# A change to a kernel

A Trainium2 kernel in raw Bass. Each change is traced through the code before it is run; then its result is given, and at the end why.

## The inputs

From the reference program:

~~~python
D_MODEL = 1024
BATCH = 1
SEQ = 256
DEPTH = 2
N_MEM = 256
N_MIXERS = 2
D_MIX = D_MODEL
ML_HEADS = 4
ML_HEAD_DIM = 192
ML_WIDTH = ML_HEADS * ML_HEAD_DIM
ML_CHUNK = 64
RG_WIDTH = 768
RG_BLOCKS = 8
RG_BLOCK_DIM = RG_WIDTH // RG_BLOCKS
RG_CONV = 4
RG_C = 8.0
XA_HEADS = 4
XA_HEAD_DIM = 64
XA_WIDTH = XA_HEADS * XA_HEAD_DIM
PEER_HEADS = 8
PEER_KEYS = 128
PEER_EXPERTS = PEER_KEYS * PEER_KEYS
PEER_HALF = 128
PEER_QDIM = 2 * PEER_HALF
PEER_TOPK = 16
PEER_TOK_BLOCK = 128
DN_ALPHA = (2 * DEPTH) ** 0.25
DN_BETA = (8 * DEPTH) ** -0.25
LN_EPS = 1e-5
N_A = (DEPTH + 1) // 2
N_B = DEPTH // 2
ML_IN = 4 * ML_WIDTH + 2 * ML_HEADS + XA_WIDTH
RG_IN = 2 * RG_WIDTH + XA_WIDTH
A_PATTERNS = ((128, 1), (512, 4), (2048, 16))
A_GROUPS = 3
A_HEADS = 8
A_HEAD_DIM = 64
A_WIDTH = A_HEADS * A_HEAD_DIM
A_BLOCK = 128
M_HEADS = 16
M_Q_LORA = 256
M_KV_LORA = 128
M_NOPE = 64
M_ROPE = 32
M_V = 64
M_WIDTH = M_HEADS * M_V
ROPE_THETA = 10000.0
Q_BLOCK = 128
REL_BUCKETS = 32
def setup_inputs(seed=0):
    out = dict(first_inputs(seed))
    for name, value in second_inputs(seed + 1).items():
        if name != "x":
            out[name + "_2"] = value
    return out
def setup_inputs(seed=0):
    import zlib
    import numpy as np
    out = dict(_drawn_inputs(seed))
    spreads = {}
    factors = {'mlstm_norm_g': 8.0,
     'rglru_conv_b': 7.681,
     'rglru_b_a': 8.0,
     'rglru_b_x': 8.0,
     'ln1_b': 3.42,
     'peer_w_q': 7.468,
     'peer_subkeys': 7.425,
     'peer_u': 8.0,
     'peer_v': 7.449,
     'ln2_b': 3.536,
     'b_ada_2': 8.0,
     'norm_g_2': 8.0,
     'q_norm_g_2': 8.0,
     'kv_norm_g_2': 8.0,
     'rel_bias_2': 3.685,
     'final_norm_g_2': 5.678}
    for name, (base, spread) in spreads.items():
        noise = np.random.default_rng([zlib.crc32(name.encode()), seed]).standard_normal(out[name].shape)
        drawn = base * np.exp(spread * noise) if base else spread * noise
        out[name] = __import__('jax').numpy.asarray(drawn.astype(out[name].dtype))
    for name, factor in factors.items():
        out[name] = (out[name] * factor).astype(out[name].dtype)
    return out
~~~

## The kernel

This version passes the check below. Parts that the changes do not touch are left out, as marked.

~~~python
from contextlib import contextmanager
import concourse.bass as bass
import numpy as np
from concourse import mybir
F32 = mybir.dt.float32
I32 = mybir.dt.int32
U32 = mybir.dt.uint32
ALU = mybir.AluOpType
ACT = mybir.ActivationFunctionType
AX = mybir.AxisListType
P = 128
T = 256
NT = T // P
D = 1024
KD = D // P
# ... lines 16 to 27 left out
XA_H, XA_D = 4, 64
XA_W = XA_H * XA_D
PE_H, PE_K, PE_TOP = 8, 128, 16
EXPERTS = PE_K * PE_K
DA_G, DA_H, DA_D = 3, 8, 64
# ... lines 33 to 42 left out
RING = 3
SLOT = KD * 512
# ... lines 45 to 54 left out
        self.sem = nc.alloc_semaphore(name)
# ... lines 56 to 60 left out
class Chain:
    def __init__(self, eng, sem):
        self.eng, self.sem, self.base, self.steps = eng, sem, 0, 0
# ... lines 64 to 68 left out
    def loop(self, count, per_turn):
        before = self.base + self.steps
        with self.eng.Fori(0, count) as i:
            self.base, self.steps = before + i * per_turn, 0
            yield i
            assert self.steps == per_turn, self.steps
        self.base, self.steps = before + count * per_turn, 0
class Run:
    def __init__(self, first, count, cols, pieces, ktiles):
        self.first, self.count, self.cols, self.pieces, self.ktiles = first, count, cols, pieces, ktiles
class Weights:
# ... lines 80 to 83 left out
    def add(self, parts, col0, cols, count):
        ktiles = sum(p[3] for p in parts)
        pieces = []
        if len(parts) == 1:
            w, row0, rows, k = parts[0]
            if k == 1:
                h = rows // 2
                pieces = [(w, row0 + i * h, h, 1, 0, i * h) for i in range(2)]
            else:
                h = k // 2
                pieces = [(w, row0, rows, h, 0, 0), (w, row0 + h * rows, rows, k - h, h, 0)]
        else:
            at = 0
            for w, row0, rows, k in parts:
                pieces.append((w, row0, rows, k, at, 0))
                at += k
        run = Run(self.total, count, cols, [(*p, col0) for p in pieces], ktiles)
        self.runs.append(run)
        self.total += count
        return run
def groups(eng, run, body):
    n, end = run.first, run.first + run.count
    while n < end and (n % RING or n < RING):
        body(n, n - run.first, n % RING, n // RING)
        n += 1
    turns = (end - n) // RING
    if turns >= 2:
        with eng.Fori(0, turns) as i:
            for s in range(RING):
                body(n + i * RING + s, (n - run.first) + i * RING + s, s, n // RING + i)
        n += turns * RING
    while n < end:
        body(n, n - run.first, n % RING, n // RING)
        n += 1
def program(nc, a, out, probe=None):
# ... lines 119 to 129 left out
    psum = nc.alloc_psum_tensor("psum", [P, 8, 512], F32)
# ... lines 131 to 137 left out
    ring = sb([P, RING, SLOT], name="ring")
    x = sb([P, NT, D], name="x")
    xT = sb([P, KD, T], name="xT")
    memT = sb([P, KD, T], name="memT")
    phase_start = place[0]
    second_start = phase_start - KD * T * 4
    weights = Weights(ring)
    landed = [sig(f"weights_landed_{s}") for s in range(RING)]
    half_done = [sig("products_half_0"), sig("products_half_1")]
    bank_read = [[sig(f"bank_{s}_{half}_read") for half in range(2)] for s in range(RING)]
# ... lines 148 to 157 left out
    summed = sig("token_tile_summed")
# ... lines 159 to 173 left out
    dotted = sig("dots_with_u")
    coefs = sig("coefficients_ready")
    added = sig("rows_of_v_added")
    staged_q = sig("queries_staged")
    key_scores = sig("key_scores_ready")
    key_scores_read = sig("key_scores_read")
    topk_step = nc.alloc_semaphore("topk_step")
    dve_chain_sem = nc.alloc_semaphore("vector_step")
    act_chain_sem = nc.alloc_semaphore("scalar_step")
    pool_chain_sem = nc.alloc_semaphore("pool_step")
    stages = []
    def stage(**engines):
        stages.append(engines)
    chains = {}
    def bank(slot, half):
        return psum[:, 2 * slot + half, :]
    def product(pe, jobs):
        for run, kind, operand, blocks in jobs:
            def body(n, g, slot, turn, run=run, kind=kind, operand=operand, blocks=blocks):
                w = weights.view(slot, run.ktiles, run.cols)
                late = not isinstance(n, int) or n >= RING
                pe.wait_ge(landed[slot].sem, (turn + 1) * 32)
                for half in range(2):
                    if late:
                        pe.wait_ge(bank_read[slot][half].sem, turn)
                    if kind == "tokens":
                        for k in range(run.ktiles):
                            act = operand(k)
                            rows = act.shape[0]
                            last = pe.matmul(bank(slot, half)[:, 0:run.cols], act[:, half * P:(half + 1) * P],
                                             w[0:rows, k, :], start=(k == 0), stop=(k == run.ktiles - 1))
                    elif kind == "row":
                        c = run.cols // 2
                        for k in range(run.ktiles):
                            last = pe.matmul(bank(slot, half)[0:1, 0:c], operand(k), w[:, k, half * c:(half + 1) * c],
                                             start=(k == 0), stop=(k == run.ktiles - 1))
                    else:
                        for h, at, c0, width in blocks:
                            if h != half:
                                continue
                            for k in range(run.ktiles):
                                last = pe.matmul(bank(slot, half)[0:width, at:at + T], w[:, k, c0:c0 + width],
                                                 operand(k), start=(k == 0), stop=(k == run.ktiles - 1))
                    last.then_inc(half_done[half].sem, 1)
            groups(pe, run, body)
    def read_out(eng, half, run, fn):
        def body(n, g, slot, turn):
            eng.wait_ge(half_done[half].sem, n + 1)
            fn(g, bank(slot, half)).then_inc(bank_read[slot][half].sem, 1)
        groups(eng, run, body)
    def read_both(eng, run, fn):
        def body(n, g, slot, turn):
            for half in range(2):
                eng.wait_ge(half_done[half].sem, n + 1)
                fn(g, half, bank(slot, half)).then_inc(bank_read[slot][half].sem, 1)
        groups(eng, run, body)
    def at(g, width):
        return bass.ds(g * width, width)
    def transpose_stage(pairs):
        base, base_out = moved.claim(len(pairs)), moved_out.claim(len(pairs))
        def tensor(pe):
            for j, (src, dst) in enumerate(pairs):
# ... lines 236 to 238 left out
                for t in range(NT):
                    last = pe.transpose(psum[0:rows, j % 8, t * P:(t + 1) * P], src(t), ident[:, :])
                last.then_inc(moved.sem, 1)
        def vector(dve):
            for j, (src, dst) in enumerate(pairs):
                dve.wait_ge(moved.sem, base + j + 1)
                dve.tensor_copy(dst, psum[0:dst.shape[0], j % 8, 0:T]).then_inc(moved_out.sem, 1)
# ... lines 246 to 308 left out
    def attention_stage(steps, scale, soft, prob, prob_t, small):
        n = len(steps)
        s0, b0, e0, t0, c0, o0, w0 = (q.claim(n) for q in (scored, biased, exped, turned, copied, attended, normed))
        def bank_s(j):
            return psum[:, 2 * (j % 2):2 * (j % 2) + 2, :].rearrange("p a b -> p (a b)")
        def bank_t(j):
            return psum[:, 4:6, :].rearrange("p a b -> p (a b)")
        def tensor(pe):
            def scores(j):
                if j >= 2:
                    pe.wait_ge(biased.sem, b0 + j - 1)
                for c, q, k in steps[j]["scores"]:
                    last = pe.matmul(bank_s(j)[:, c:c + k.shape[1]], q, k, start=True, stop=True)
                last.then_inc(scored.sem, 1)
            scores(0)
            for j in range(n):
                if j + 1 < n:
                    scores(j + 1)
# ... lines 327 to 330 left out
                for c in range(w // P):
                    last = pe.transpose(bank_t(j)[:, c * P:(c + 1) * P], prob[:, j % 2, c * P:(c + 1) * P], ident[:, :])
                last.then_inc(turned.sem, 1)
# ... lines 334 to 336 left out
                for c, val in enumerate(steps[j]["values"]):
                    last = pe.matmul(psum[:, 6 + j % 2, 0:val.shape[1]], prob_t[:, j % 2, c * P:(c + 1) * P], val,
                                     start=(c == 0), stop=(c == w // P - 1))
                last.then_inc(attended.sem, 1)
        def vector(dve):
            v = chains["vector"]
            def finish(j):
# ... lines 344 to 346 left out
                steps[j]["write"](dve, psum[:, 6 + j % 2, :], small[:, 2, j % 2:j % 2 + 1]).then_inc(normed.sem, 1)
# ... lines 348 to 360 left out
        def scalar(act):
            def copy(j):
                w = steps[j]["width"]
                act.wait_ge(turned.sem, t0 + j + 1)
                if j >= 2:
                    act.wait_ge(attended.sem, o0 + j - 1)
                act.copy(prob_t[:, j % 2, 0:w], bank_t(j)[:, 0:w]).then_inc(copied.sem, 1)
            for j in range(n):
# ... lines 369 to 375 left out
                if j >= 1:
                    copy(j - 1)
            copy(n - 1)
# ... lines 379 to 402 left out
    transpose_stage([(lambda t, c=c: x[:, t, c * P:(c + 1) * P], xT[:, c, :]) for c in range(KD)]
                    + [(lambda t, c=c: mem_tok[:, t, c * P:(c + 1) * P], memT[:, c, :]) for c in range(KD)])
    def x_transposes():
        transpose_stage([(lambda t, c=c: x[:, t, c * P:(c + 1) * P], xT[:, c, :]) for c in range(KD)])
# ... lines 407 to 428 left out
    def cross_attention(layer, xqT, kmT, vm, mix):
# ... lines 430 to 432 left out
        for h in range(XA_H):
            lo = XA_D * (h % 2)
            for t in range(NT):
                steps.append(dict(
                    scores=[(0, xqT[lo:lo + XA_D, h // 2, t * P:(t + 1) * P], kmT[lo:lo + XA_D, h // 2, :])],
# ... lines 438 to 442 left out
    def kv_jobs(layer, kmT, vm):
        w = a["xattn_w_kv"][layer]
        rk = weights.add([(w, 0, P, KD)], 0, XA_W, 1)
        rv = weights.add([(w, 0, P, KD)], XA_W, XA_W, 1)
        mem_k = lambda k: memT[:, k, :]
        jobs = [(rk, "features", mem_k, [(0, 0, 0, P), (1, 0, P, P)]), (rv, "tokens", mem_k, None)]
        def scalar(act):
            read_out(act, 0, rk, lambda g, b: act.copy(kmT[:, 0, :], b[:, 0:T]))
            read_out(act, 0, rv, lambda g, b: act.copy(vm[:, 0, :], b[:, 0:XA_W]))
        def vector(dve):
            read_out(dve, 1, rk, lambda g, b: dve.tensor_copy(kmT[:, 1, :], b[:, 0:T]))
            read_out(dve, 1, rv, lambda g, b: dve.tensor_copy(vm[:, 1, :], b[:, 0:XA_W]))
        return jobs, scalar, vector
    def residual_product(parts, cols, operand):
        run = weights.add(parts, 0, cols, D // cols)
        def tensor(pe):
            product(pe, [(run, "tokens", operand, None)])
        def vector(dve):
            read_both(dve, run, lambda g, t, b: dve.scalar_tensor_tensor(
# ... lines 462 to 464 left out
    def mlstm_layer(layer):
        place[0] = phase_start
        w = a["mlstm_w_in"][layer // 2]
# ... lines 468 to 483 left out
        bg = a["mlstm_b_gates"][layer // 2]
        need, load = load_params([
            (bi[:, :], column(bg[0:ML_H], ML_H)), (bf[:, :], column(bg[ML_H:2 * ML_H], ML_H)),
            (normg[:, :], row(a["mlstm_norm_g"][layer // 2], P, ML_W)),
            (gain[:, :], row(a["ln1_g"][layer], P, D)), (shift[:, :], row(a["ln1_b"][layer], P, D))])
        qk = weights.add([(w, 0, P, KD)], 0, 384, 4)
        rv = weights.add([(w, 0, P, KD)], 2 * ML_W, 384, 2)
        ro = weights.add([(w, 0, P, KD)], 3 * ML_W, 384, 2)
        rg = weights.add([(w, 0, P, KD)], 4 * ML_W, 2 * ML_H + XA_W, 1)
        kvj, kv_act, kv_dve = kv_jobs(layer, kmT, vm)
        x_k = lambda k: xT[:, k, :]
        def tensor(pe):
            product(pe, [
                (qk, "features", x_k, [(0, 0, 0, 96), (0, T, 96, 96), (1, 0, 192, 96), (1, T, 288, 96)]),
                (rv, "tokens", x_k, None), (ro, "tokens", x_k, None),
                (rg, "features", x_k, [(0, 0, 0, ML_H), (0, T, ML_H, ML_H), (1, 0, 8, P), (1, T, 8 + P, P)])] + kvj)
        def two(b, rows):
            return b[0:rows, :].rearrange("p (a t) -> p a t", a=2)
        def scalar(act):
            load(act)
            read_out(act, 0, qk, lambda g, b: act.copy(qkT[:, bass.ds(g * 4, 2), :], two(b, 96)))
            read_out(act, 0, rv, lambda g, b: act.copy(vext[:, 0, bass.ds(g * 2, 2), 0:ML_D],
                                                       b[:, 0:384].rearrange("p (h d) -> p h d", h=2)))
            read_out(act, 0, ro, lambda g, b: act.activation(so[:, 0, at(g, 384)], b[:, 0:384], ACT.Sigmoid))
# ... lines 508 to 511 left out
            read_out(act, 0, rg, gates)
            kv_act(act)
        def vector(dve):
            read_out(dve, 1, qk, lambda g, b: dve.tensor_copy(qkT[:, bass.ds(g * 4 + 2, 2), :], two(b, 96)))
            read_out(dve, 1, rv, lambda g, b: dve.tensor_copy(vext[:, 1, bass.ds(g * 2, 2), 0:ML_D],
                                                              b[:, 0:384].rearrange("p (h d) -> p h d", h=2)))
            read_out(dve, 1, ro, lambda g, b: dve.tensor_copy(so[:, 1, at(g, 384)], b[:, 0:384]))
            dve.memset(vext[:, :, :, ML_D:ML_D + 1], 1.0)
            read_out(dve, 1, rg, lambda g, b: dve.tensor_copy(xqT[:, :, :], two(b, P)))
# ... lines 521 to 550 left out
        def tensor(pe):
            for t in range(NT):
                pe.transpose(psum[:, t, 0:ML_H], am[:, t * P:(t + 1) * P], ident[0:ML_H, 0:ML_H])
                pe.transpose(psum[:, 2 + t, 0:ML_H], z2[:, t * P:(t + 1) * P], ident[0:ML_H, 0:ML_H])
            for h in range(ML_H):
                pe.matmul(psum[:, 4 + h // 2, (h % 2) * T:(h % 2) * T + T], head_rows[:, h, :], mrun[:, :],
                          start=True, stop=True)
        stage(tensor=tensor)
        def vector(dve):
            for t in range(NT):
                dve.tensor_copy(cols[:, t, 0, :], psum[:, t, 0:ML_H])
                dve.tensor_copy(cols[:, t, 1, :], psum[:, 2 + t, 0:ML_H])
# ... lines 563 to 566 left out
        def tensor(pe):
            for h in range(n):
                if h >= 2:
                    pe.wait_ge(normed.sem, w0 + h - 1)
                for s, off, width in spans:
                    for d in range(2):
                        last = pe.matmul(psum[:, h % 2, off:off + width], qkT[:, 8 + 2 * h + d, s * P:(s + 1) * P],
                                         qkT[:, 2 * h + d, s * P:T], start=(d == 0), stop=(d == 1))
                last.then_inc(scored.sem, 1)
        def vector(dve):
            v = chains["vector"]
            def exponents(h):
                for s, off, width in spans:
                    v(dve.scalar_tensor_tensor(
                        out=w_t[:, h % 2, off:off + width],
                        in0=psum[:, 4 + h // 2, (h % 2) * T + s * P:(h % 2) * T + T], scalar=cols[:, s, 0, h:h + 1],
# ... lines 583 to 585 left out
            for h in range(n):
# ... lines 587 to 591 left out
                for s, off, width in spans:
                    ins = dve.scalar_tensor_tensor(out=p_t[:, h, s, s * P:T], in0=psum[:, h % 2, off:off + width],
# ... lines 594 to 606 left out
        def tensor(pe):
            for j, (h, t) in enumerate(items2):
                for s in range(t + 1):
                    pe.matmul(psum[:, j, 0:ML_D + 1], p_t[:, h, s, t * P:(t + 1) * P], vext[:, s, h, :],
# ... lines 611 to 617 left out
        def vector(dve):
            v = chains["vector"]
            for j, (h, t) in enumerate(items2):
                v(dve.tensor_copy(num[:, t, h, :], psum[:, j, 0:ML_D + 1]))
# ... lines 622 to 645 left out
        cross_attention(layer, xqT, kmT, vm, mix)
        mixT = sb([P, KD, T], name="mixT")
        transpose_stage([(lambda t, c=c: mix[:, t, c * P:(c + 1) * P], mixT[:, c, :]) for c in range(KD)])
        residual_product([(a["w_out"][layer], 0, P, KD)], 512, lambda k: mixT[:, k, :])
        layer_norm_stage(gain, shift)
        x_transposes()
    def rglru_layer(layer):
        place[0] = phase_start
        j2 = layer // 2
# ... lines 655 to 669 left out
        need, load = load_params(
            [(cw[:, k, :], per_channel(a["rglru_conv_w"][j2, k])) for k in range(CONV)] + [
# ... lines 672 to 675 left out
                (gain[:, :], row(a["ln1_g"][layer], P, D)), (shift[:, :], row(a["ln1_b"][layer], P, D))])
        rgate = weights.add([(w, 0, P, KD)], 0, 384, 2)
        rxr = weights.add([(w, 0, P, KD)], RG_W, 384, 2)
        rxq = weights.add([(w, 0, P, KD)], 2 * RG_W, XA_W, 1)
        kvj, kv_act, kv_dve = kv_jobs(layer, kmT, vm)
        x_k = lambda k: xT[:, k, :]
        four = [(0, 0, 0, 96), (0, T, 96, 96), (1, 0, 192, 96), (1, T, 288, 96)]
        def tensor(pe):
            product(pe, [(rgate, "features", x_k, four), (rxr, "features", x_k, four),
                         (rxq, "features", x_k, [(0, 0, 0, P), (1, 0, P, P)])] + kvj)
        def two(b):
            return b[0:RG_B, :].rearrange("p (a t) -> p a t", a=2)
        def scalar(act):
            load(act)
            read_both(act, rgate, lambda g, h, b: act.activation(gate[:, bass.ds(g * 4 + 2 * h, 2), :], two(b), ACT.Gelu))
            read_out(act, 0, rxr, lambda g, b: act.copy(xr[:, bass.ds(g * 4, 2), CONV - 1:], two(b)))
            read_out(act, 0, rxq, lambda g, b: act.copy(xqT[:, 0, :], b[:, 0:T]))
            kv_act(act)
        def vector(dve):
            dve.memset(xr[:, :, 0:CONV - 1], 0.0)
            read_out(dve, 1, rxr, lambda g, b: dve.tensor_copy(xr[:, bass.ds(g * 4 + 2, 2), CONV - 1:], two(b)))
            read_out(dve, 1, rxq, lambda g, b: dve.tensor_copy(xqT[:, 1, :], b[:, 0:T]))
# ... lines 698 to 712 left out
        def tensor(pe):
            for m, wm in enumerate((wa, wx)):
                for g in range(RG_G):
                    pe.matmul(psum[0:RG_B, 4 * m + g // 2, (g % 2) * T:(g % 2) * T + T], wm[:, g, :], xc[:, g, :],
# ... lines 717 to 740 left out
        def scalar(act):
# ... lines 742 to 744 left out
            for g in range(RG_G):
                c(act.activation(r[:, g, :], psum[0:RG_B, g // 2, (g % 2) * T:(g % 2) * T + T], ACT.Sigmoid,
                                 bias=ba[:, g:g + 1]))
            for g in range(RG_G):
                ins = act.activation(i_g[:, g, :], psum[0:RG_B, 4 + g // 2, (g % 2) * T:(g % 2) * T + T], ACT.Sigmoid,
# ... lines 750 to 764 left out
        cross_attention(layer, xqT, kmT, vm, Shift())
        transpose_stage([(lambda t, c=c: mix[:, t, c * P:(c + 1) * P], haT[:, c, :]) for c in range(2)])
        residual_product([(a["w_out"][layer], 0, RG_B, RG_G), (a["w_out"][layer], RG_W, P, 2)], 256,
# ... lines 768 to 770 left out
    def peer(layer):
# ... lines 772 to 774 left out
        n = NT * PE_H
        gain, shift = sb([P, D], name="ln2_g"), sb([P, D], name="ln2_b")
        sk = sb([P, 2, P], name="subkeys")
        skT = sb([P, 2, P], name="subkeysT")
        qT = sb([P, NT, 2 * PE_H, P], name="peer_qT")
        ids = sb([P, n * K], U32, name="expert_ids")
        gw = sb([P, n * K], name="gate_weights")
        qs = sb([P, 2, P], name="q_staged")
# ... lines 783 to 786 left out
        scores = sb([P, 2 * P], name="key_scores")
        cand = sb([P, K, K], name="sums")
# ... lines 789 to 791 left out
        ab = sb([P, 2, K], U32, name="key_places")
        abf = sb([P, 2, K], name="key_places_f")
        hot = sb([P, K, K], name="one_hot")
        sel = sb([P, 2, K], name="chosen_keys")
        ge = sb([P, K], name="gate_exp")
        gkf, gki = sb([P, K], name="gate_turns"), sb([P, K], I32, name="gate_power")
        gsum = sb([P, 1], name="gate_sum")
        rows = sb([P, GATHER, 2 * D], name="expert_rows")
        products = sb([P, 2, D], name="products_with_u")
        idx = sb([P, 2, GATHER], U32, name="slot_ids")
        dots = sb([P, GATHER], name="dots")
        gel = sb([P, GATHER], name="gelu_dots")
        coef = sb([P, GATHER], name="coefs")
        diag = sb([P, GATHER, P], name="coefs_on_diagonal")
# ... lines 806 to 812 stand in the diff
        q0, k0, r0, i0 = staged_q.claim(n), key_scores.claim(n), key_scores_read.claim(n), routed.claim(n)
        a0, e0 = gates_reduced.claim(n), gates_exped.claim(n)
        g0 = [gathered[s].claim(16 * (slots // GATHER)) for s in range(GATHER)]
# ... lines 816 to 852 stand in the diff
                for half in range(2):
                    last = pe.matmul(sums[t][half], zeros[:, 0:P], x[:, t, half * 512:(half + 1) * 512],
# ... lines 855 to 866 stand in the diff
                        pe.wait_ge(coefs.sem, cf0 + m * (K // PAIR) + s // PAIR + 1)
                    for half in range(2):
# ... lines 869 to 893 stand in the diff
            wide = lambda x2: x2.unsqueeze(2).to_broadcast([P, K, K])
# ... lines 895 to 901 stand in the diff
                    v(dve.match_replace(wk[:, s, :], sv[:, s, 0:8], sc, LOWEST))
                    v(dve.max(sv[:, s, 8:16], wk[:, s, :]))
                    v(dve.max_index(si[:, s, 0:8], sv[:, s, 0:8], sc))
                    v(dve.max_index(si[:, s, 8:16], sv[:, s, 8:16], wk[:, s, :]))
                dve.tensor_copy(sif[:, :, :], si[:, :, :]).then_inc(key_scores_read.sem, 1)
                v(dve.tensor_tensor(cand[:, :, :], wide(sv[:, 0, :]), tall(sv[:, 1, :]), ALU.add))
            def best_experts(v, m):
                v(dve.max(bv[:, 0:8], flat(cand[:, :, :])))
                v(dve.match_replace(flat(cleft[:, :, :]), bv[:, 0:8], flat(cand[:, :, :]), LOWEST))
                v(dve.max(bv[:, 8:16], flat(cleft[:, :, :])))
                v(dve.max_index(bidx[:, 0:8], bv[:, 0:8], flat(cand[:, :, :])))
                v(dve.max_index(bidx[:, 8:16], bv[:, 8:16], flat(cleft[:, :, :])))
                v(dve.tensor_scalar(ab[:, 0, :], bidx[:, :], 4, None, ALU.logical_shift_right))
                v(dve.tensor_scalar(ab[:, 1, :], bidx[:, :], K - 1, None, ALU.bitwise_and))
# ... lines 916 to 920 left out
                v(dve.tensor_scalar(sel[:, 0, :], sel[:, 0, :], float(PE_K), float(layer * EXPERTS), ALU.mult, ALU.add))
# ... lines 922 to 930 left out
            def dot(m, t, s):
                at_ = s % GATHER
                dve.wait_ge(gathered[at_].sem, g0[at_] + (m * turns + s // GATHER) * 16 + 16)
                if not isinstance(m, int) or m * K + s >= 2:
# ... lines 935 to 938 left out
            def body(m, t):
                dve.sem_clear(topk_step)
                v = Chain(dve, topk_step)
                if ahead(m, 1):
                    best_experts(v, m + 1)
                for s in range(GATHER):
                    dot(m, t, s)
                if ahead(m, 1):
                    gates(v, m + 1)
                if ahead(m, 2):
                    best_keys(v, m + 2)
                for s in range(GATHER, K):
                    dot(m, t, s)
            dve.wait_ge(params_in.sem, need)
            dve.wait_ge(moved.sem, base + 1)
            for s in range(2):
                ins = dve.tensor_copy(skT[:, s, :], psum[:, 6 + s, 0:P])
# ... lines 956 to 962 left out
            over_turns(body, lambda count: dve.Fori(0, count))
            v = chains["vector"]
            for t in range(NT):
                dve.wait_ge(summed.sem, sum0 + t + 1)
                for half in range(2):
                    xh = x[:, t, half * 512:(half + 1) * 512]
                    v(dve.scalar_tensor_tensor(out=xh, in0=xh, scalar=ALPHA, in1=sums[t][half],
                                               op0=ALU.mult, op1=ALU.add))
        def scalar(act):
            c_ = chains["scalar"]
            def stage_queries(m):
                if not isinstance(m, int) or m >= 1:
                    act.wait_ge(key_scores.sem, k0 + m)
                act.copy(qs[:, :, :], qT[:, :, :, :].rearrange("p t h n -> p (t h) n")[:, bass.ds(m * 2, 2), :])\
                    .then_inc(staged_q.sem, 1)
            def gate_exp(m):
# ... lines 979 to 986 stand in the diff
                    gate_exp(m + 1)
                for c in range(K // PAIR):
                    s = c * PAIR % GATHER
                    act.wait_ge(dotted.sem, dt0 + m * K + (c + 1) * PAIR)
                    c_(act.activation(gel[:, s:s + PAIR], dots[:, s:s + PAIR], ACT.Gelu))
                    for q in range(PAIR):
                        ins = act.activation(coef[:, s + q:s + q + 1], gel[:, s + q:s + q + 1], ACT.Copy,
                                             scale=gw[:, bass.ds(m * K + c * PAIR + q, 1)])
                    c_(ins)
                    for q in range(PAIR):
# ... lines 997 to 1007 stand in the diff
                for u in range(turns):
                    pool_.sem_clear(ids_staged)
                    if u == 0:
                        pool_.wait_ge(routed.sem, i0 + m + 1)
                    for s in range(GATHER):
                        if s % PAIR == 0:
                            if not isinstance(m, int) or m * turns + u >= 1:
                                pool_.wait_ge(added.sem, ad0 + (m * turns + u - 1) * GATHER + s + PAIR)
                            pool_.tensor_copy(idx[:, u, s:s + PAIR], ids[:, bass.ds(m * K + u * GATHER + s, PAIR)])\
                                .then_inc(ids_staged, 1)
                            pool_.wait_ge(ids_staged, s // PAIR + 1)
                        pool_.indirect_dma_start(
                            out=rows[:, s, :], out_offset=None, in_=table,
                            in_offset=bass.IndirectOffsetOnAxis(ap=idx[:, u, s:s + 1], axis=0))\
                            .then_inc(gathered[s].sem, 16)
            over_turns(body, lambda count: pool_.Fori(0, count))
# ... lines 1024 to 1027 left out
    def second_setup():
# ... lines 1029 to 1032 left out
        c_col = sb([P, KD], name="silu_c")
        keep.update(cosn=cosn, bias0=bias0, bias1=bias1, c_col=c_col)
# ... lines 1035 to 1046 left out
        cin = sb([P, KD], name="c_in")
# ... lines 1048 to 1068 left out
        def tensor(pe):
            wait(pe)
            for g in range(DA_G):
                pe.matmul(psum[0:DA_H, g, 0:SPAN], tab[:, g * DA_H:(g + 1) * DA_H], hot[:, :], start=True, stop=True)
# ... lines 1073 to 1075 left out
        def vector(dve):
            v = chains["vector"]
            for g in range(DA_G):
                v(dve.scalar_tensor_tensor(out=rows[:, g, :], in0=psum[0:DA_H, g, :], scalar=float(DA_D) ** 0.5,
# ... lines 1080 to 1113 left out
        def tensor(pe):
            for h in range(DA_H):
# ... lines 1116 to 1118 left out
                pe.matmul(psum[:, b, 0:DA_G * P], exchange[:, :], skew0[:, h, :], start=True, stop=True)
                pe.matmul(psum[:, b + 1, 0:512], exchange[:, :], skew1[:, h, 0:512], start=True, stop=True)
                pe.matmul(psum[:, b + 2, 0:DA_G * T - 512], exchange[:, :], skew1[:, h, 512:DA_G * T],
                          start=True, stop=True).then_inc(moved.sem, 1)
        def vector(dve):
            for h in range(DA_H):
                b = 4 * (h % 2)
                dve.wait_ge(moved.sem, m0 + h + 1)
                dve.tensor_copy(bias0[:, h, :, :].rearrange("p g k -> p (g k)"), psum[:, b, 0:DA_G * P])
                dve.tensor_copy(bias1[:, h, :, :].rearrange("p g k -> p (g k)"),
                                psum[:, b + 1:b + 3, :].rearrange("p a b -> p (a b)")[:, 0:DA_G * T])\
                    .then_inc(moved_out.sem, 1)
        stage(tensor=tensor, vector=vector)
    def second_layer(layer):
        w = a["w_in_2"][layer]
# ... lines 1134 to 1144 left out
        need, load = load_params([
            (normg[:, :], row(a["norm_g_2"][layer], P, D)),
            (bada[:, :], row(a["b_ada_2"][layer], 1, 3 * D))])
        rada = weights.add([(a["w_ada_2"][layer], 0, P, KD)], 0, 512, 6)
        def tensor(pe):
            product(pe, [(rada, "row", lambda k: keep["c_col"][:, k:k + 1], None)])
# ... lines 1151 to 1153 left out
        def vector(dve):
            dve.wait_ge(params_in.sem, need)
            read_both(dve, rada, lambda g, h, b: dve.tensor_tensor(
# ... lines 1157 to 1159 left out
        def tensor(pe):
            for c in range(6):
                pe.matmul(psum[:, c, :], ones[0:1, 0:P], modr[:, c * 512:(c + 1) * 512], start=True, stop=True)
        stage(tensor=tensor, vector=rv, scalar=rs)
        def vector(dve):
            v = chains["vector"]
            for c in range(2):
                v(dve.tensor_scalar(modb[:, 1, c * 512:(c + 1) * 512], psum[:, 2 + c, :], 1.0, None, ALU.add))
            for t in range(NT):
                v(dve.tensor_tensor(h_tok[:, t, :], h_tok[:, t, :], modb[:, 1, :], ALU.mult))
                for c in range(2):
                    v(dve.tensor_tensor(h_tok[:, t, c * 512:(c + 1) * 512], h_tok[:, t, c * 512:(c + 1) * 512],
                                        psum[:, c, :], ALU.add))
        def scalar(act):
            for c in range(2):
                act.copy(modb[:, 2, c * 512:(c + 1) * 512], psum[:, 4 + c, :])
        stage(vector=vector, scalar=scalar)
        transpose_stage([(lambda t, c=c: h_tok[:, t, c * P:(c + 1) * P], xT[:, c, :]) for c in range(KD)])
        place[0] = at_phase
        qT = sb([P, 12, T], name="da_qT")
# ... lines 1180 to 1184 left out
        rq = weights.add([(w, 0, P, KD)], 0, 512, 3)
        rk = weights.add([(w, 0, P, KD)], 1536, 512, 3)
        rv_ = weights.add([(w, 0, P, KD)], 3072, 512, 3)
        rz = weights.add([(w, 0, P, KD)], 4608, 512, 1)
        x_k = lambda k: xT[:, k, :]
        four = [(0, 0, 0, P), (0, T, P, P), (1, 0, 2 * P, P), (1, T, 3 * P, P)]
        def tensor(pe):
            product(pe, [(rq, "features", x_k, four), (rk, "features", x_k, four), (rv_, "tokens", x_k, None),
# ... lines 1193 to 1195 left out
        def scalar(act):
            for run, dst in ((rq, qT), (rk, kT)):
                read_out(act, 0, run, lambda g, b: act.copy(dst[:, bass.ds(g * 4, 2), :], two(b)))
            read_out(act, 0, rv_, lambda g, b: act.copy(vt[:, 0, at(g, 512)], b))
            read_both(act, rz, lambda g, t, b: act.activation(az[:, t, :], b, ACT.Silu))
        def vector(dve):
            for run, dst in ((rq, qT), (rk, kT)):
                read_out(dve, 1, run, lambda g, b: dve.tensor_copy(dst[:, bass.ds(g * 4 + 2, 2), :], two(b)))
            read_out(dve, 1, rv_, lambda g, b: dve.tensor_copy(vt[:, 1, at(g, 512)], b))
        stage(tensor=tensor, scalar=scalar, vector=vector)
        steps = []
        for h in range(DA_H):
            lo = DA_D * (h % 2)
            for t in range(NT):
                keys = (t + 1) * P
                blk = lambda g: g * 4 + h // 2
                steps.append(dict(
                    scores=[(g * keys, qT[lo:lo + DA_D, blk(g), t * P:(t + 1) * P], kT[lo:lo + DA_D, blk(g), 0:keys])
# ... lines 1214 to 1237 left out
        need_latent, load_latent = load_params([(qg[:, :], row(a["q_norm_g_2"][layer], P, LA_Q)),
                                  (kg[:, :], row(a["kv_norm_g_2"][layer], P, LA_KV))])
        rc = weights.add([(w, 0, P, KD)], 5120, 416, 1)
        rmz = weights.add([(w, 0, P, KD)], 5536, 512, 2)
        def tensor(pe):
            product(pe, [(rc, "tokens", x_k, None), (rmz, "tokens", x_k, None)])
        def scalar(act):
            load_latent(act)
            read_out(act, 0, rc, lambda g, b: act.copy(lat[:, 0, :], b[:, 0:416]))
            read_both(act, rmz, lambda g, t, b: act.activation(mz[:, t, at(g, 512)], b, ACT.Silu))
            act.wait_ge(params_in.sem, need_latent)
        def vector(dve):
            read_out(dve, 1, rc, lambda g, b: dve.tensor_copy(lat[:, 1, :], b[:, 0:416]))
# ... lines 1251 to 1278 left out
        ruq = weights.add([(a["w_uq_2"][layer], 0, P, 2)], 0, 384, 4)
        def tensor(pe):
            product(pe, [(ruq, "tokens", lambda k: latT[:, k, :], None)])
        def scalar(act):
            read_out(act, 0, ruq, lambda g, b: act.copy(
                qk[:, 0, bass.ds(g * 4, 4), :], b[:, 0:384].rearrange("p (h d) -> p h d", h=4)))
        def vector(dve):
            read_out(dve, 1, ruq, lambda g, b: dve.tensor_copy(
# ... lines 1287 to 1295 left out
        rukv = weights.add([(a["w_ukv_2"][layer], 0, P, 1)], 0, 512, 4)
        def tensor(pe):
            product(pe, [(rukv, "tokens", lambda k: latT[:, 2, :], None)])
        def split(copy, t):
            def fn(g, b):
                b4 = b.rearrange("p (h d) -> p h d", h=4)
                copy(qk[:, t, bass.ds(g * 4, 4), 0:LA_NOPE], b4[:, :, 0:LA_NOPE])
                return copy(vm[:, t, at(g, 256)].rearrange("p (h d) -> p h d", h=4), b4[:, :, LA_NOPE:])
            return fn
        def scalar(act):
            read_out(act, 0, rukv, split(act.copy, 0))
        def vector(dve):
            read_out(dve, 1, rukv, split(dve.tensor_copy, 1))
# ... lines 1309 to 1313 left out
        ymT = sb([P, KD, T], name="ymT")
# ... lines 1315 to 1318 left out
        for h in range(LA_H):
            for t in range(NT):
                keys = (t + 1) * P
                steps.append(dict(
                    scores=[(0, qkT[:, 0, h, t * P:(t + 1) * P], qkT[:, 1, h, 0:keys])],
# ... lines 1324 to 1329 left out
        transpose_stage([(lambda t, c=c: ym[:, t, c * P:(c + 1) * P], ymT[:, c, :]) for c in range(KD)])
        place[0] = merge_at
        mg = sb([P, NT, 2 * D], name="merge_gates")
        mT = sb([P, KD, T], name="mergedT")
        rm = weights.add([(w, 0, P, KD)], 6560, 512, 4)
        ra = weights.add([(a["w_out_a_2"][layer], 0, P, 4)], 0, 512, 2)
        rb = weights.add([(a["w_out_b_2"][layer], 0, P, KD)], 0, 512, 2)
        ro = weights.add([(a["w_o_2"][layer], 0, P, KD)], 0, 512, 2)
        def tensor(pe):
            product(pe, [(rm, "tokens", x_k, None)])
        def scalar(act):
            read_both(act, rm, lambda g, t, b: act.activation(mg[:, t, at(g, 512)], b, ACT.Sigmoid))
        stage(tensor=tensor, scalar=scalar)
        def tensor(pe):
            product(pe, [(ra, "tokens", lambda k: yaT[:, k, :], None), (rb, "tokens", lambda k: ymT[:, k, :], None)])
        def vector(dve):
            for run, off in ((ra, 0), (rb, D)):
                read_both(dve, run, lambda g, t, b: dve.tensor_tensor(
# ... lines 1348 to 1354 left out
        transpose_stage([(lambda t, c=c: mg[:, t, c * P:(c + 1) * P], mT[:, c, :]) for c in range(KD)])
        def tensor(pe):
            product(pe, [(ro, "tokens", lambda k: mT[:, k, :], None)])
        g2 = modb[:, 2, :]
        def vector(dve):
            read_both(dve, ro, lambda g, t, b: dve.tensor_tensor(
# ... lines 1361 to 1391 left out
    with nc.Block() as block:
        @block.sync
        def _(sp):
# ... lines 1395 to 1397 left out
            for run in weights.runs:
                def body(n, g, slot, turn, run=run):
                    view = weights.view(slot, run.ktiles, run.cols)
                    col = g * run.cols
                    if not isinstance(n, int):
                        col = sp.snap(col)
                        need = sp.snap(n - (RING - 1))
                        sp.wait_ge(half_done[1].sem, need)
                    elif n >= RING:
                        sp.wait_ge(half_done[1].sem, n - (RING - 1))
                    for w, row0, rows, k, k0, p0, col0 in run.pieces:
                        src = w[row0:row0 + rows * k, :].rearrange("(k p) c -> p k c", p=rows)
                        sp.dma_start(view[p0:p0 + rows, k0:k0 + k, :], src[:, :, bass.ds(col + col0, run.cols)])\
                            .then_inc(landed[slot].sem, 16)
                groups(sp, run, body)
# ... lines 1413 to 1464 left out
~~~

## The check

Each version is built for the chip and then run in the instruction-level simulator with its race detector on. The run must end, and the outputs must be finite and agree with the reference within bounds. A version can fail by a data race, a semaphore race, a deadlock, NaN or inf, wrong values, a read of memory that it has not written, or a refusal by the build. The simulator fills memory that was never written with NaN and refuses most reads of bytes that still belong to an earlier tile. The race detector takes semaphore waits and drains, with what follows from them, as order. Queue order serves between TensorE's matmuls and transposes, except in the row-tile case below; on another engine it does not order a compute instruction's write after an earlier compute instruction's read, whatever the distance. It also counts as data races, when nothing orders them, two engines on one PSUM bank and 32-partition quadrant, reads included; two matmuls from different row tiles of one tiling mode into one bank and quadrant; and two Pool instructions in which different Q7 cores both read or both write the same 16 partitions, the cores being counted from each operand's start partition. A wait on an engine's compute instruction covers its earlier compute instructions. Most reads of SBUF or PSUM bytes last written under another tensor's name are refused, padding included.

## Change 1, to the kernel above

~~~diff
--- before.py
+++ after.py
@@ -806,7 +806,7 @@
         need, load = load_params([
             (sk[:, :, :], a["peer_subkeys"][layer].rearrange("s k c -> k s c")),
             (gain[:, :], row(a["ln2_g"][layer], P, D)), (shift[:, :], row(a["ln2_b"][layer], P, D))])
-        rq = [weights.add([(a["peer_w_q"][layer], 0, P, KD)], c * 512, 512, 1) for c in range(4)]
+        rq = [weights.add([(a["peer_w_q"][layer], 0, P, KD)], h * 2 * P, 2 * P, 1) for h in range(PE_H)]
         per_ring = GATHER // PAIR
         turns = K // GATHER
         slots = n * K
@@ -816,37 +816,33 @@
         dt0, cf0, ad0 = dotted.claim(slots), coefs.claim(slots // PAIR), added.claim(slots)
         sum0 = summed.claim(NT)
         base, base_out = moved.claim(1), moved_out.claim(1)
-        slot_a, slot_b = rq[0].first % RING, rq[1].first % RING
-        sums = [[psum[:, 6 + half, :] for half in range(2)], [bank(slot_a, half) for half in range(2)]]
-        def scores_bank(m):
-            return bank(slot_a if isinstance(m, int) and m < 2 else slot_b, 0)
-        group_in = {1: 2, 3: 3}
+        sums = [[psum[:, 6 + half, :] for half in range(2)], [psum[:, 2 + half, :] for half in range(2)]]
+        scores_bank = psum[:, 0, 2 * P:4 * P]
         def over_turns(body, loop):
-            for m in range(4):
+            for m in range(PE_H):
                 body(m, 0)
-            for t, first, end in ((0, 4, PE_H), (1, PE_H, n - 2)):
-                with loop(end - first) as i:
-                    body(i + first, t)
+            with loop(PE_H - 2) as i:
+                body(i + PE_H, 1)
             for m in (n - 2, n - 1):
                 body(m, 1)
         def ahead(m, k):
             return not isinstance(m, int) or m + k < n
-        def query_group(pe, c):
-            product(pe, [(rq[c], "features", lambda k: xT[:, k, :],
-                          [(0, 0, 0, P), (0, T, P, P), (1, 0, 2 * P, P), (1, T, 3 * P, P)])])
-        def read_queries(act, c):
-            read_both(act, rq[c], lambda g, h, b: act.copy(
-                qT[:, :, 4 * c + 2 * h:4 * c + 2 * h + 2, :].rearrange("p t a n -> p a t n"),
-                b.rearrange("p (a t n) -> p a t n", a=2, t=NT)))
+        def makes_queries(m):
+            return isinstance(m, int) and m + 2 < PE_H
+        def head_queries(pe, h):
+            product(pe, [(rq[h], "features", lambda k: xT[:, k, :], [(0, 0, 0, P), (1, 0, P, P)])])
+        def read_queries(act, h):
+            read_both(act, rq[h], lambda g, half, b: act.copy(
+                qT[:, :, 2 * h + half, :], b[:, 0:T].rearrange("p (t n) -> p t n", t=NT)))
             for half in range(2):
-                act.wait_ge(bank_read[rq[c].first % RING][half].sem, rq[c].first // RING + 1)
+                act.wait_ge(bank_read[rq[h].first % RING][half].sem, rq[h].first // RING + 1)
         def tensor(pe):
             def key_product(m):
                 pe.wait_ge(staged_q.sem, q0 + m + 1)
                 if not isinstance(m, int) or m >= 1:
                     pe.wait_ge(key_scores_read.sem, r0 + m)
                 for s in range(2):
-                    last = pe.matmul(scores_bank(m)[:, s * P:(s + 1) * P], qs[:, s, :], skT[:, s, :],
+                    last = pe.matmul(scores_bank[:, s * P:(s + 1) * P], qs[:, s, :], skT[:, s, :],
                                      start=True, stop=True)
                 last.then_inc(key_scores.sem, 1)
             def zero_sum(t, start):
@@ -855,12 +851,14 @@
                                      start=start, stop=not start)
                 return last
             def body(m, t):
-                if isinstance(m, int) and m in group_in:
-                    query_group(pe, group_in[m])
+                if makes_queries(m):
+                    head_queries(pe, m + 2)
                 if ahead(m, 2):
                     key_product(m + 2)
                 if isinstance(m, int) and m == 0:
                     zero_sum(0, True)
+                if isinstance(m, int) and m == PE_H - 1:
+                    zero_sum(1, True)
                 for s in range(K):
                     at_ = s % GATHER
                     if at_ % PAIR == 0:
@@ -869,25 +867,18 @@
                         last = pe.matmul(sums[t][half], diag[:, at_, :],
                                          rows[:, at_, D + half * 512:D + (half + 1) * 512], start=False, stop=False)
                     last.then_inc(added.sem, 1)
-            query_group(pe, 0)
+                if isinstance(m, int) and m == PE_H - 1:
+                    zero_sum(0, False).then_inc(summed.sem, 1)
+            head_queries(pe, 0)
             pe.wait_ge(params_in.sem, need)
             for s in range(2):
                 last = pe.transpose(psum[:, 6 + s, 0:P], sk[:, s, :], ident[:, :])
             last.then_inc(moved.sem, 1)
             pe.wait_ge(moved_out.sem, base_out + 1)
             key_product(0)
+            head_queries(pe, 1)
             key_product(1)
-            query_group(pe, 1)
-            for m in range(4):
-                body(m, 0)
-            with pe.Fori(0, PE_H - 4) as i:
-                body(i + 4, 0)
-            zero_sum(0, False).then_inc(summed.sem, 1)
-            zero_sum(1, True)
-            with pe.Fori(0, PE_H - 2) as i:
-                body(i + PE_H, 1)
-            for m in (n - 2, n - 1):
-                body(m, 1)
+            over_turns(body, lambda count: pe.Fori(0, count))
             zero_sum(1, False).then_inc(summed.sem, 1)
         def vector(dve):
             flat = lambda x3: x3.rearrange("p a b -> p (a b)")
@@ -895,7 +886,7 @@
             tall = lambda x2: x2.unsqueeze(1).to_broadcast([P, K, K])
             def best_keys(v, m):
                 dve.wait_ge(key_scores.sem, k0 + m + 1)
-                v(dve.tensor_copy(scores[:, :], scores_bank(m)[:, 0:2 * P]))
+                v(dve.tensor_copy(scores[:, :], scores_bank[:, 0:2 * P]))
                 for s in range(2):
                     sc = scores[:, s * P:(s + 1) * P]
                     v(dve.max(sv[:, s, 0:8], sc))
@@ -979,8 +970,8 @@
                 act.wait_ge(gates_reduced.sem, a0 + m + 1)
                 exp_rest(act, c_, ge[:, :]).then_inc(gates_exped.sem, 1)
             def body(m, t):
-                if isinstance(m, int) and m in group_in:
-                    read_queries(act, group_in[m])
+                if makes_queries(m):
+                    read_queries(act, m + 2)
                 if ahead(m, 2):
                     stage_queries(m + 2)
                 if ahead(m, 1):
@@ -997,11 +988,10 @@
                         ins = act.activation(diag[:, s + q, :], ident[:, :], ACT.Copy, scale=coef[:, s + q:s + q + 1])
                     ins.then_inc(coefs.sem, 1)
             load(act)
-            read_queries(act, 0)
-            stage_queries(0)
-            stage_queries(1)
+            for h in range(2):
+                read_queries(act, h)
+                stage_queries(h)
             gate_exp(0)
-            read_queries(act, 1)
             over_turns(body, lambda count: c_.loop(count, 2 + 2 * (K // PAIR)))
         def pool(pool_):
             def body(m, t):
~~~

### Trace

1. Hunks in diff order.
 - `rq`: four runs of 512 columns become eight runs of 256, one per head. This shifts the ring position `n`, slot and bank of all later runs.
 - Banks: `sums[1]` is now fixed at banks 2 and 3, and `scores_bank` is bank 0, columns 256 to 511, for all heads. The slot-derived banks are gone.
 - `over_turns`: turns 0 to 7 are unrolled, then a loop of 6 runs, then the last two turns. `makes_queries`, `head_queries` and `read_queries` work per head.
 - PE body: the query product for head m+2 precedes `key_product(m + 2)`. `zero_sum(1, True)` and `zero_sum(0, False)` move into m = 7.
 - PE prologue: head 0, key 0, head 1, key 1.
 - DVE: the scores copy reads the fixed bank. ACT: `read_queries(m + 2)` in the body and two interleaved heads in the prologue.

2. Run sizes. `add` with one part, KD = 8, 256 columns: two pieces of 4 k-tiles, so two DMAs give 32 on `landed[slot]`, matching `(turn + 1) * 32`. A view of 8 × 256 fits `SLOT = KD * 512`. The blocks `(0, 0, 0, P), (1, 0, P, P)` put column block 0 in half 0 and block 1 in half 1, each [128, 256]. `read_queries` writes `qT[:, :, 2 * h + half, :]`, shape [128, 2, 128], from `b[:, 0:T]` split as (t n). `stage_queries(m)` flattens (t h) and takes rows 2m and 2m+1, so head h at t = 0 reads 2h and 2h+1, as written. For m ≥ 8 it reads t = 1 rows, all written by turn 5. Shapes and indices agree.

3. Where do the new runs fall in the ring? Counting printed `weights.add` calls for layer 0's mLSTM: qk 4, rv 2, ro 2, rg 1, key/value 1 + 1, which is 11. `residual_product(..., 512, ...)` adds D // 512 = 2, making 13. Lines before it are partly left out, but no printed run precedes these. So in `peer(0)` `rq[h].first` = 13 + h: head 0 is n = 13, slot 1, banks 2 and 3; head 1 is n = 14, slot 2, banks 4 and 5; head 2 is n = 15, slot 0, banks 0 and 1; head 3 is slot 1; head 5 is slot 0. Whatever the offset, eight consecutive runs visit slot 0 within heads 0 to 2, so a query product shares bank 0 with the scores.

4. Can the columns save it? The query product uses `bank(slot, half)[:, 0:run.cols]`-style columns 0 to 255, and the scores use 256 to 511, so bytes are disjoint. The Trainium skill's PSUM page says that a collision goes by bank and quadrant, disjoint columns included, and that a TensorE write against a VectorE read raises it. Ordering is therefore needed.

5. Steady turns first: does PE's head product in turn m+1 come after DVE's read in `best_keys(m + 2)` of turn m? DVE's body does dots for s below GATHER, then `gates`, then `best_keys(v, m + 2)`, then dots GATHER to K−1. The buffer `idx` of two turns points to GATHER = 8 with K = 16. PE's later products wait `coefs`, which ACT raises after `act.wait_ge(dotted.sem, ...)` on those later dots. The wait on a later dot covers the earlier `best_keys` read. So head 5 (n = 18, slot 0) in turn 3 is ordered behind `best_keys(4)` of turn 2. That closes by the coefs wait.

6. The start has no such turn before it. PE order in `peer(0)`: `head_queries(pe, 0)`, the subkey transposes, `key_product(0)`, `head_queries(pe, 1)`, `key_product(1)`, then body(0) with `head_queries(pe, 2)`, then `key_product(2)`.
 - `key_product(1)` waits `key_scores_read` at r0 + 1, so DVE has read head 0's scores. It then writes head 1's scores into bank 0 and increments `key_scores`.
 - DVE answers `best_keys` for head 1 with `dve.tensor_copy(scores[:, :], scores_bank[:, 0:2 * P])`, a read of bank 0 on all quadrants. Its exact place is in left-out lines, but its `key_scores` wait puts it after `key_product(1)`.
 - PE goes straight to `head_queries(2)`, n = 15, slot 0, turn 5. Its waits are `landed[0]` ≥ 192 and `bank_read[0][0]` ≥ 5.

7. Do those waits imply the DVE read? `bank_read[0][0]` reaches 5 with the reader of n = 12, in the residual product before the peer stage. `landed[0]` comes from sync, which waits `half_done[1]` ≥ 15 − 2 = 13, PE's own product of n = 12. Neither follows from `best_keys(1)`. The wait for that read, `pe.wait_ge(key_scores_read.sem, r0 + m)` with m = 2, sits in `key_product(2)`, after the query product. Nothing orders bank 0's write against DVE's read.

8. Does an ACT path supply it? ACT's `stage_queries(1)` precedes `key_product(1)`; `read_queries(2)` waits on PE's product rather than preceding it. No path. The faulty pair stands.

9. Layer 1, briefly: 21 after eight runs, rglru adds 2 + 2 + 1 + 2 = 7 and the residual adds 4, so `rq[0].first` = 32, slot 2. Head 1 is n = 33, slot 0, and `head_queries(pe, 1)` now stands directly after `key_product(0)`, with the same unordered DVE read of bank 0 for head 0. A second instance.

10. Remaining places. `zero_sum(1, True)` at m = 7 writes banks 2 and 3; the last query use there is head 6, n = 19, slot 1, made in turn 4. ACT waits `bank_read` before staging, and PE waits `staged_q`, so it is clear. `zero_sum(0, False)` closes banks 6 and 7 after turn 7's products on PE's queue. Accumulation in banks 2, 3, 6 and 7 is not shared with bank 0's `start=True` clears.

11. Deadlock? PE key 0 needs ACT's stage 0; ACT's `read_queries(1)` needs PE's head 1, which needs only weights; stage 1 needs `key_scores` 1, already raised. In body(0), ACT reads head 2 after `gate_exp(0)`, which needs DVE's `gates_reduced` for head 0. No cycle. `c_.loop` counts 2 + 2·(K // PAIR) steps for looped turns, where `makes_queries` is false, so the assert is untouched.

12. Weighing: the build has no visible reason to refuse and no earlier value fault appears. The data are disjoint in columns, so the conflict is of banks. Met first is `head_queries(2)` of `peer(0)` writing bank 0 against the DVE copy of head 1's scores, unordered on every schedule. The forecast is a data race reported as a PSUM bank conflict.

Verdict before the run: it fails with a data race (chance of passing: 4 in 100).

### Result

The version failed with a data race.

~~~text
PsumBankConflict: PSUM bank conflict (core 0): DVE READ(psum) and the earlier PE WRITE(psum) both use PSUM bank 0, partitions 0-31, and nothing orders them: the earlier instruction is PE instruction #474 and engine DVE is only synchronized with PE instructions through #466.
Prior Instruction I-1270 :  PE Matmult out=[dt.float32@psum_set:[[4096, 128], [1, 256]]] in=[dt.float32@xT_10_58_set+1792:[[2048, 128], [1, 256]], dt.float32@ring_8_56_set+1792:[[12288, 128], [1, 128]]] start_tensor_calc=False stop_tensor_calc=True tile_size=(128, 128) tile_position=(0, 0)  update:S[products_half_0]++1
Current Instruction I-9819 : DVE TensorCopy wait:S[key_scores_ready]>=2 out=[dt.float32@key_scores_70_118_set:[[256, 128], [1, 256]]] in=[dt.float32@psum_set+256:[[4096, 128], [1, 256]]]  update:S[topk_step]++1
~~~

## Trying a fix

Steps 6 and 7 found this fault: DVE's `key_scores_ready` >= 2 copy is head 1's scores, PE #474 belongs to `head_queries(2)`, bank 0. Step 9 names its layer 1 twin. Waiting in `head_queries` for the preceding head's `key_scores_read` mends both.

~~~diff
--- before.py
+++ after.py
@@ -831,4 +831,6 @@
             return isinstance(m, int) and m + 2 < PE_H
         def head_queries(pe, h):
+            if h >= 1:
+                pe.wait_ge(key_scores_read.sem, r0 + h)
             product(pe, [(rq[h], "features", lambda k: xT[:, k, :], [(0, 0, 0, P), (1, 0, P, P)])])
         def read_queries(act, h):
~~~

The count r0 + h is raised after head h-1's scores were copied, so every query product from head 1 on follows that read, whatever its slot. ACT's query reads precede `staged_q`, which the next `key_product` awaits. The new risk is a deadlock, but `best_keys(0)` needs only head 0, and `key_product` already makes the same wait for the same head. Left-out DVE prologue lines and a fault further on remain the doubt. Chance of passing: 88 in 100.

The patched version passed the check.

The run confirms that the added wait cures the fault in the simulator; the patched version was not run on a chip. Layer 1's instance was never tested alone. `best_keys(0)` "needs only head 0" is loose: `key_product(0)` also waits for the subkey transposes' read-out. The wait also holds head 1 in layer 0 and head 2 in layer 1, which use other slots and need no such order; testing `rq[h].first % RING == 0` beside `h >= 1` would spare them, though no run tried that.

## Why change 1 failed

The deciding rule, in the check and on the Trainium skill's PSUM page, is bank and quadrant, so disjoint columns do not help. Before the change `slot_a` held the scores of heads 0 and 1 and `slot_b` the later ones; group 1 went to `slot_b` and group 2 to the third slot.

A run of the failing version on the chip could go wrong: the page measures `PSUM_COLLISION` and wrong reads when such accesses overlap.

The trace in hindsight. The forecast was right. Steps 6 and 7 decided it: they name the pair and show that `bank_read[0][0]` ≥ 5 and `landed[0]` ≥ 192 do not cover the DVE read.

Step 11 is false in "which needs only weights": head 1, run 14, slot 2, also waits `bank_read[2]` ≥ 4 on both halves, met by run 11's readers, so no cycle follows.

Step 3's start of 13 counts printed calls and assumes that the unprinted lines add no run; the message's bank 0 supports it. Step 4 quotes the form of the "tokens" branch; the "features" branch writes `[0:width, at:at + T]`, which is columns 0 to 255 all the same. Step 5's "GATHER = 8 with K = 16" is inferred from printed uses such as `idx`, since both definitions are left out. Step 6 left DVE's exact place open; the message settles that nothing orders the read.

Step 9's second instance was never reported by a run. In the patched version the wait at `r0 + 1` stands before head 1's product and covers it.

To carry over. When a change gives a PSUM buffer a fixed bank beside products that rotate through ring slots, list each product's slot. Where a product shares a bank and quadrant with the buffer, check that the waits order the buffer's last read before the product, and the product's read-out before the buffer's next write, even where the columns are disjoint.
